# A change to a kernel

A Trainium2 kernel in Tile for eight cores. Each change is traced through the code before it is run; then its result is given, and at the end why.

## The inputs

From the reference program:

~~~python
D_MODEL = 1024
BATCH = 1
SEQ = 512
DEPTH = 2
GRID_W = 64
CTX_LEN = 256
N_EVEN = (DEPTH + 1) // 2
N_ODD = DEPTH // 2
LAST_EVEN = (DEPTH - 1) - (DEPTH - 1) % 2
EPS = 1e-6
N_MOD = 9
D_FF = 2816
A_HEADS = D_MODEL // 256
A_HEAD_DIM = 64
A_V_DIM = 2 * A_HEAD_DIM
A_WIDTH = A_HEADS * A_V_DIM
Q_BLOCK = 128
ROPE_BASE = 10000.0
ROPE_FREQS = A_HEAD_DIM // 4
B_GROUPS = D_MODEL // 256
B_GROUP_CH = 128
B_WIDTH = B_GROUPS * B_GROUP_CH
B_CHUNK = 128
Q_COLS = A_HEADS * 2 * A_HEAD_DIM
K_COLS = A_HEADS * 2 * A_HEAD_DIM
V_COLS = A_HEADS * A_V_DIM
Z_COLS = 2 * B_WIDTH
IN_COLS = Q_COLS + K_COLS + V_COLS + Z_COLS
MIX_WIDTH = A_WIDTH + B_WIDTH
C_GROUPS = 4
C_GROUP_CH = D_MODEL // C_GROUPS
kernel_name = "hybrid_diffattn_gmlp_fnet_macaron_dit"
_first_inputs = setup_float32
_narrow_inputs = setup_float32
~~~

The reference program's inputs, by name, type and shape, before any split over the cores:

~~~text
x: bfloat16 [1, 512, 1024]
c: bfloat16 [1, 1024]
ctx: bfloat16 [1, 256, 1024]
c_ctx: bfloat16 [1024]
ada_w: bfloat16 [2, 1024, 9216]
ada_b: bfloat16 [2, 9216]
ffn_w_gu: bfloat16 [2, 2, 1024, 5632]
ffn_w_down: bfloat16 [2, 2, 2816, 1024]
mix_w_in: bfloat16 [1, 1024, 2560]
mix_w_out: bfloat16 [1, 1024, 1024]
diff_lambda: bfloat16 [1, 4, 64]
diff_subln_g: bfloat16 [1, 128]
sgu_norm_g: bfloat16 [1, 4, 128]
sgu_norm_b: bfloat16 [1, 4, 128]
sgu_w: bfloat16 [1, 4, 128, 128]
sgu_b: bfloat16 [1, 4, 128]
fourier_w_out: bfloat16 [1, 1024, 1024]
fourier_b_out: bfloat16 [1, 1024]
final_norm_g: bfloat16 [1024]
~~~

## The kernel

This version passes the check below. Parts that the changes do not touch are left out, as marked.

~~~python
import math
import ml_dtypes
import numpy as np
import concourse.bass as bass
from concourse import mybir
BF = mybir.dt.bfloat16
F32 = mybir.dt.float32
I32 = mybir.dt.int32
ALU = mybir.AluOpType
ACT = mybir.ActivationFunctionType
AX = mybir.AxisListType
ET = mybir.EngineType
GROUPS = [list(range(8))]
EPS = 1e-6
KT = 8
HID = 352
W = 16
LAM_INIT = 0.8 - 0.6 * math.exp(0.0)
GELU_A = 0.044715
GELU_C = math.sqrt(2.0 / math.pi)
def input_shard_spec():
    ab = ("core_a", "core_b")
    return {
        "sgu_w": (None, ab, None, None),
        "sgu_norm_g": (None, ab, None),
        "sgu_norm_b": (None, ab, None),
        "sgu_b": (None, ab, None),
    }
def _own_rows(r):
    return np.array([c * 128 + r * 16 + i for c in range(4) for i in range(16)])
def _rope_tables():
    l = np.arange(512)
    pos = np.stack([l // 64, l % 64], 0).astype(np.float64)
    inv = 10000.0 ** (-np.arange(16) / 16.0)
    ang = np.zeros((64, 512))
    for d in range(64):
        ang[d] = pos[d // 32] * inv[d % 16]
    ang = np.concatenate([ang, ang], 0)
    full = np.stack([np.cos(ang), np.sin(ang)], 1)
    half = np.zeros((2, 128, 2, 256))
    for s in range(2):
        for g in range(2):
            c = 2 * g + s
            half[s, :, :, g * 128:(g + 1) * 128] = full[:, :, c * 128:(c + 1) * 128]
    return full.astype(ml_dtypes.bfloat16), half.astype(ml_dtypes.bfloat16)
def _perm():
    p = np.zeros((128, 128), np.float32)
    for m in range(128):
        if (m % 32) < 16:
            p[m + 16, m] = -1.0
        else:
            p[m - 16, m] = 1.0
    return p
def _dft_tables():
    n = np.arange(256)
    a = 2 * np.pi * np.outer(n, n) / 256
    s = math.sqrt(1.0 / math.sqrt(512 * 256))
    ch = np.stack([np.cos(a), -np.sin(a)], 1) * s
    ch = ch.reshape(2, 128, 2, 256).transpose(1, 0, 2, 3)
    l = np.arange(512)
    b = 2 * np.pi * np.outer(l, l) / 512
    out = np.zeros((8, 128, 4, 2, 64))
    for r in range(8):
        rows = _own_rows(r)
        for t in range(4):
            lp = np.arange(128) + t * 128
            out[r, :, t, 0] = np.cos(b[np.ix_(lp, rows)])
            out[r, :, t, 1] = np.sin(b[np.ix_(lp, rows)])
    out *= s
    return ch.astype(ml_dtypes.bfloat16), out.astype(ml_dtypes.bfloat16)
def kernel(tc, ins, outs):
    nc = tc.nc
    out = outs[0]
    dve, act, pe, sync, pool = nc.vector, nc.scalar, nc.tensor, nc.sync, nc.gpsimd
    bfc = lambda a: np.ascontiguousarray(a).astype(ml_dtypes.bfloat16)
    ident_d = nc.inline_tensor(bfc(np.eye(128)), name="c_ident")
    perm_d = nc.inline_tensor(bfc(_perm()), name="c_perm")
    rfull, rhalf = _rope_tables()
    ropek_d = nc.inline_tensor(rfull, name="c_ropek")
    ropeq_d = nc.inline_tensor(rhalf, name="c_ropeq")
    dch, dseq = _dft_tables()
    dch_d = nc.inline_tensor(dch, name="c_dftc")
    dseq_d = nc.inline_tensor(dseq, name="c_dftl")
    with (
        tc.sbuf_pool(name="cst", bufs=1) as cst,
        tc.sbuf_pool(name="wts", bufs=1) as wts,
        tc.sbuf_pool(name="wff", bufs=2) as wff,
        tc.sbuf_pool(name="xch", bufs=1) as xch,
        tc.sbuf_pool(name="wk", bufs=2) as wk,
        tc.psum_pool(name="ps", bufs=6) as psp,
        tc.psum_pool(name="pl", bufs=2) as plp,
        tc.manual_schedule(engines={ET.PE, ET.Pool, ET.DVE, ET.Activation, ET.SP}),
    ):
        def psum(shape, dt=F32):
            return psp.tile(shape, dt, name="b", tag="b")
        def plong(shape, dt=F32):
            return plp.tile(shape, dt, name="h", tag="h")
        def after(ld, trig):
            if trig is not None:
                tc.add_manual_dep(
                    ld.ins, trig.ins.name,
                    mybir.DependencyInfo(mybir.DependencyClass.Sync, mybir.DependencyReason.DATA),
                    reason="pace",
                )
            return ld
        def warm(n):
            ps = psum([128, 512])
            for i in range(n):
                pe.matmul(ps[:].rearrange("p (a b) -> p a b", a=4), ones_ms[:], ones_ms[:].unsqueeze(1).to_broadcast([128, 4, 128]), start=(i == 0), stop=(i == n - 1))
        def bc(ap, w):
            return ap.unsqueeze(2).to_broadcast([ap.shape[0], ap.shape[1], w])
        def xpair(name):
            return xch.tile([128, 2, 8, 128], BF, name=name, tag="x4k", bufs=12)
        def xbufs(name, n):
            ps = [xpair(f"{name}{i}") for i in range(n // 2)]
            return [ps[i // 2][:, i % 2] for i in range(n)]
        cvec = cst.tile([16, 128], BF, name="cvec")
        act.dma_start(out=cvec[0:8, :], in_=ins["c"][0, :].rearrange("(k p) -> k p", p=128))
        act.dma_start(out=cvec[8:16, :], in_=ins["c_ctx"][:].rearrange("(k p) -> k p", p=128))
        ident = cst.tile([128, 128], BF, name="ident")
        act.dma_start(out=ident[:], in_=ident_d[:, :])
        pid = nc.sync.partition_id()
        half = nc.tensor.partition_id() % 2
        head = pid // 2
        xrow = cst.tile([128, 1024], BF, name="xrow", tag="t2")
        xsrc = ins["x"][0].rearrange("(c r) d -> c r d", c=4)
        sync.dma_start(out=xrow[0:64, :], in_=xsrc[:, bass.ds(pid * 16, 16), :])
        csrc = ins["ctx"][0].rearrange("(c r) d -> c r d", c=2)
        sync.dma_start(out=xrow[64:96, :], in_=csrc[:, bass.ds(pid * 16, 16), :])
        ada0 = wts.tile([128, 8, 1152], BF, name="ada0", tag="ada")
        a0f = ada0[:].rearrange("p a b -> p (a b)")
        def ada_load(l, col, n, name, wt, trig=None, parts=1):
            bt = cst.tile([1, n], BF, name=name + "b")
            src = ins["ada_w"][l, :, bass.ds(pid * n + col, n)].rearrange("(t p) n -> p t n", p=128)
            for q in range(len(trig) if isinstance(trig, list) else parts):
                sl = slice(q * 8 // parts, (q + 1) * 8 // parts)
                tr = trig[q] if isinstance(trig, list) else trig
                after(sync.dma_start(out=wt[:, sl, :], in_=src[:, sl, :]), tr)
            after(sync.dma_start(out=bt[:], in_=ins["ada_b"][l:l + 1, bass.ds(pid * n + col, n)]), trig[0] if isinstance(trig, list) else trig)
            return wt, bt
        adaA = ada_load(0, 0, 384, "adaA", a0f[:, 0:3072].rearrange("p (a b) -> p a b", a=8))
        def ffn_tiles():
            return (wff.tile([128, 8, 2, HID], BF, name="gu"), wff.tile([128, 3, 1024], BF, name="dn"))
        def load_gu(wt, l, f, hf, trig=None, lo=0, hi=8):
            after(sync.dma_start(
                out=wt[0][:, lo:hi, hf, :],
                in_=ins["ffn_w_gu"][l, f, lo * 128:hi * 128, bass.ds(pid * HID + hf * 2816, HID)].rearrange("(t p) n -> p t n", p=128)), trig)
        def load_dn(wt, l, f, trig=None):
            wd = ins["ffn_w_down"][l, f, bass.ds(pid * HID, HID), :]
            after(sync.dma_start(out=wt[1][:, 0:2, :], in_=wd[0:256, :].rearrange("(t p) n -> p t n", p=128)), trig)
            after(sync.dma_start(out=wt[1][0:96, 2, :], in_=wd[256:352, :]), trig)
        ffn1 = ffn_tiles()
        load_gu(ffn1, 0, 0, 0)
        load_gu(ffn1, 0, 0, 1, None, 0, 6)
        ones_ms = cst.tile([128, 128], BF, name="ones_ms")
        pool.memset(ones_ms[:], 1.0 / 1024)
        lamv = cst.tile([128, 2, 2], F32, name="lamv")
        pool.memset(lamv[:], 1.0)
        dmy = cst.tile([128, 2], F32, name="dmy")
        ones_r = cst.tile([1, 128], BF, name="ones_r")
        pool.memset(ones_r[:], 1.0)
        e_hi = float(np.float32(ml_dtypes.bfloat16(EPS)))
        epsr = cst.tile([1, 2, 128], BF, name="epsr")
        pool.memset(epsr[:, 0, :], e_hi)
        pool.memset(epsr[:, 1, :], EPS - e_hi)
        def square(xv, w):
            sq = wk.tile([128, 8, w], BF, name=f"sq{w}")
            act.activation(out=sq[:], in_=xv, func=ACT.Square)
            return sq
        def mean_sq(sq, w):
            ps = psum([128, w])
            for k in range(KT):
                pe.matmul(ps[:], ones_ms[:], sq[:, k, :], start=(k == 0), stop=False)
            pe.matmul(ps[:], epsr[0:1, 0, :], ones_r[0:1, 0:w], start=False, stop=False)
            pe.matmul(ps[:], epsr[0:1, 1, :], ones_r[0:1, 0:w], start=False, stop=True)
            return ps
        def weave(*gens):
            gens = list(gens)
            while gens:
                for g in list(gens):
                    if next(g, gens) is gens:
                        gens.remove(g)
        def rsqrt83_g(v, shape):
            n = shape[1]
            y = wk.tile(shape, F32, name=f"rs_y{n}")
            t = wk.tile(shape, F32, name=f"rs_t{n}")
            dve.tensor_scalar(out=y[:].bitcast(I32), in0=v.bitcast(I32), scalar1=-0.5, scalar2=1597463007.0,
                              op0=ALU.mult, op1=ALU.add)
            yield
            dve.tensor_tensor(out=t[:], in0=y[:], in1=v, op=ALU.mult)
            yield
            dve.tensor_tensor(out=t[:], in0=t[:], in1=y[:], op=ALU.mult)
            yield
            dve.scalar_tensor_tensor(out=t[:], in0=t[:], scalar=-10.0 / 3.0, in1=t[:], op0=ALU.add, op1=ALU.mult)
            yield
            dve.scalar_tensor_tensor(out=y[:], in0=t[:], scalar=5.0, in1=y[:], op0=ALU.add, op1=ALU.mult)
            return y
        def rsqrt83(v, shape):
            out = []
            def run():
                out.append((yield from rsqrt83_g(v, shape)))
            weave(run())
            return out[0]
        class Norm:
            def __init__(self, xv, w, sc, sh, outv):
                self.xv, self.w, self.sc, self.sh, self.outv = xv, w, sc, sh, outv
            def scale(self):
                self.xs = wk.tile([128, 8, self.w], F32, name=f"xs{self.w}")
                dve.tensor_tensor(out=self.xs[:], in0=self.xv, in1=bc(self.sc, self.w), op=ALU.mult)
            def square(self):
                self.sq = square(self.xv, self.w)
            def finish_g(self):
                w = self.w
                y = yield from rsqrt83_g(mean_sq(self.sq, w)[:], [128, w])
                yb = y[:].unsqueeze(1).to_broadcast([128, 8, w])
                yield
                if self.sh is None:
                    dve.tensor_tensor(out=self.outv, in0=self.xs[:], in1=yb, op=ALU.mult)
                else:
                    dve.tensor_tensor(out=self.xs[:], in0=self.xs[:], in1=yb, op=ALU.mult)
                    yield
                    dve.tensor_tensor(out=self.outv, in0=self.xs[:], in1=bc(self.sh, w), op=ALU.add)
            def finish(self):
                weave(self.finish_g())
        def prep(src, add, mul, name):
            t = cst.tile([128, 8], F32, name=name)
            dve.tensor_scalar(out=t[:], in0=src, scalar1=mul, scalar2=add, op0=ALU.mult, op1=ALU.add)
            return t[:]
        R38 = 3.0 / 8.0
        scale1 = lambda src, name: prep(src, R38, R38, name)
        class Block:
            def __init__(self, cc):
                self.cc, self.i = cc, 0
            def send(self, dst, src, **k):
                cc = self.cc
                sem = cc.sems[self.i]
                self.i += 1
                inc = cc.remote_dma_broadcast_einops(dst, src, remote_sem=sem, **k)
                cc.wait_inc(sem, inc, acquire=[dst])
                return cc.last_trigger
            def gather(self, dst, src, pat="R p f -> S p R f", **sizes):
                return self.send(dst, src, repeat=pat, sizes=sizes or None)
            def a2a(self, dst, src):
                return self.send(dst, src, rearrange="R p S f -> S p R f")
        def ada_mm(wb, ntile, nv, name, later=False):
            wt, bt = wb
            mine = cst.tile([128, ntile, nv], F32, name=f"mine{name}")
            ps = psum([128, ntile, nv])
            for t in range(ntile):
                for k in range(KT):
                    pe.matmul(ps[:, t, :], wt[:, k, t * 128:(t + 1) * 128], scT[:, 0:nv, k], start=(k == 0), stop=False)
                pe.matmul(ps[:, t, :], bt[0:1, t * 128:(t + 1) * 128], ones_r[0:1, 0:nv], start=False, stop=True)
            def copy():
                dve.tensor_copy(out=mine[:], in_=ps[:])
                return mine
            return copy if later else copy()
        def ada(blk, wb, ntile, nv, name, ev):
            mine = ada_mm(wb, ntile, nv, name)
            t = blk.gather(ev[:], mine[:].rearrange("p a b -> p (a b)"))
            return ev[:].rearrange("p r (t v) -> p (r t) v", v=nv), t
        xT = cst.tile([128, 8, 64], F32, name="xT")
        cT = cst.tile([128, 8, 32], F32, name="cT")
        xcol = lambda c: xT[:, :, c * W:(c + 1) * W]
        acts = {}
        sent = {}
        def up(key, wt, evf, hts, later=False):
            gu = wt[0]
            if key not in acts:
                acts[key] = wk.tile([128, 3, 128], BF, name="actT", bufs=3)
            a = acts[key]
            fin = []
            for ht in hts:
                m = 128 if ht < 2 else 96
                ps = psum([128, 2, 128])
                for hf in range(2):
                    for k in range(KT):
                        pe.matmul(ps[0:m, hf, :].rearrange("p (r w) -> p r w", w=W), gu[:, k, hf, ht * 128:ht * 128 + m], evf(k),
                                  start=(k == 0), stop=(k == KT - 1))
                def evac(ht=ht, m=m, ps=ps):
                    s = wk.tile([128, 128], BF, name="sil", bufs=3)
                    act.activation(out=s[0:m, :], in_=ps[0:m, 0, :], func=ACT.Silu)
                    dve.tensor_tensor(out=a[0:m, ht, :], in0=s[0:m, :], in1=ps[0:m, 1, :], op=ALU.mult)
                if later:
                    fin.append(evac)
                else:
                    evac()
            return fin
        class Down:
            def __init__(self, blk, key, wt, rcv):
                self.blk, self.dn, self.a, self.rcv = blk, wt[1], acts.pop(key), rcv
                self.snd = wk.tile([128, 8, 8, W], BF, name="snd", bufs=2)
            def half(self, b):
                ps = psum([128, 4, 128])
                for j in range(4):
                    mt = b * 4 + j
                    for t in range(3):
                        kk = 128 if t < 2 else 96
                        pe.matmul(ps[:, j, :], self.dn[0:kk, t, mt * 128:(mt + 1) * 128], self.a[0:kk, t, :], start=(t == 0), stop=(t == 2))
                act.activation(out=self.snd[:, :, b * 4:b * 4 + 4, :], in_=ps[:].rearrange("p j (s w) -> p s j w", w=W), func=ACT.Copy)
            def send(self):
                return self.blk.a2a(self.rcv, self.snd[:].rearrange("p s k w -> p s (k w)"))
        class Post:
            def __init__(self, rcv, xv, gate, sc, sh, ship, on_pe=False):
                self.rcv, self.xv, self.gate, self.ship, self.on_pe = rcv, xv, gate, ship, on_pe
                self.hh = wk.tile([128, 8, W], BF, name="hh", bufs=3)
                self.norm = Norm(xv, W, sc, sh, self.hh[:])
            def a_g(self):
                t = wk.tile([128, 8, W], F32, name="red")
                if self.on_pe:
                    ps = psum([128, 128])
                    for r in range(8):
                        pe.matmul(ps[:], ident[:], self.rcv[:, r, :], start=(r == 0), stop=(r == 7))
                    src = ps
                else:
                    src = wk.tile([128, 128], F32, name="redr")
                    dve.tensor_reduce(out=src[:], in_=self.rcv.rearrange("p r f -> p f r"), axis=AX.X, op=ALU.add)
                    yield
                dve.tensor_tensor(out=t[:], in0=src[:].rearrange("p (k w) -> p k w", w=W), in1=bc(self.gate, W), op=ALU.mult)
                yield
                dve.tensor_tensor(out=self.xv, in0=self.xv, in1=t[:], op=ALU.add)
                yield
                self.norm.scale()
            def a(self):
                weave(self.a_g())
            def b(self):
                self.norm.square()
            def c(self):
                self.norm.finish()
                return self.ship(self.hh)
            def all(self):
                self.a()
                self.b()
                return self.c()
        def shipper(blk, dst):
            return lambda hh: blk.gather(dst, hh[:].rearrange("p k w -> p (k w)"))
        pend = []
        def step(key, wt, rhs, dn=None, post=None, defer=False):
            t = None
            up(key, wt, rhs, [0])
            p = pend.pop() if pend else None
            if p:
                p.norm.finish()
            if dn:
                dn.half(0)
            if post:
                post.a()
            if dn:
                dn.half(1)
                t = dn.send()
            if p:
                sent[key - 1] = p.ship(p.hh)
            up(key, wt, rhs, [1])
            if post:
                post.b()
            up(key, wt, rhs, [2])
            if post and defer:
                pend.append(post)
            elif post:
                sent[key] = post.c()
            return t
        evA = xch.tile([128, 8, 6], F32, name="evA")
        evB1 = xch.tile([128, 8, 4], F32, name="evB1")
        ej0 = xpair("ej0")[:].rearrange("p a r (k w) -> p a r k w", w=W)
        ej = [None] + [xpair(f"ej{j}")[:].rearrange("p a b c -> p (a b c)").rearrange("p (r k w) -> p r k w", r=8, k=8) for j in (1, 2)]
        hev = [xpair(f"hev{j}")[:].rearrange("p a r (k w) -> p a r k w", w=W) for j in range(3)]
        rcv1 = xbufs("rcv1_", 6)
        outsA = [evA[:], evB1[:], ej0] + ej[1:] + hev + rcv1
        with tc.collective(replica_groups=GROUPS, shared_outs=outsA, sems=18, stream="a") as cc:
            A = Block(cc)
            scv = cst.tile([16, 128], BF, name="scv")
            act.activation(out=scv[:], in_=cvec[:], func=ACT.Silu)
            pt = psum([128, 16], BF)
            pe.transpose(pt[:], scv[:], ident[0:16, 0:16])
            scT = cst.tile([128, 2, 8], BF, name="scT")
            dve.tensor_copy(out=scT[:].rearrange("p a b -> p (a b)"), in_=pt[:])
            ptx = psum([128, 8, 96], BF)
            for k in range(KT):
                pe.transpose(ptx[:, k, :], xrow[0:96, k * 128:(k + 1) * 128], ident[0:96, 0:96])
            dve.tensor_copy(out=xT[:, :, 0:32], in_=ptx[:, :, 0:32])
            sq0 = square(xT[:, :, 0:32], 32)
            act.activation(out=xT[:, :, 32:64], in_=ptx[:, :, 32:64], func=ACT.Copy)
            act.activation(out=cT[:], in_=ptx[:, :, 64:96], func=ACT.Copy)
            xn0 = cst.tile([128, 2, 8, W], BF, name="xn0")
            y0 = rsqrt83(mean_sq(sq0, 32)[:], [128, 32])
            mA, tA = ada(A, adaA, 3, 2, "A", evA)
            load_gu(ffn1, 0, 0, 1, tA, 6, 8)
            for c in range(2):
                dve.tensor_tensor(out=xn0[:, c], in0=xcol(c), in1=y0[:, c * W:(c + 1) * W].unsqueeze(1).to_broadcast([128, 8, W]), op=ALU.mult)
            for c in range(2):
                trig = A.gather(ej0[:, c].rearrange("p r k w -> p r (k w)"), xn0[:, c].rearrange("p k w -> p (k w)"))
            warm(6)
            load_dn(ffn1, 0, 0, trig)
            adaB1 = ada_load(0, 3072, 256, "adaB1", a0f[:, 3072:5120].rearrange("p (a b) -> p a b", a=8), trig)
            sh_x, sh_c = mA[:, 0:8, 0], mA[:, 0:8, 1]
            sc_x = scale1(mA[:, 8:16, 0], "sc1x")
            shx = cst.tile([128, 8], F32, name="shx")
            dve.tensor_copy(out=shx[:], in_=sh_x)
            sc_c = scale1(mA[:, 8:16, 1], "sc1c")
            g_x = prep(mA[:, 16:24, 0], 0.0, 0.5, "g1x")
            g_c = prep(mA[:, 16:24, 1], 0.0, 0.5, "g1c")
            evmt = cst.tile([128, 2, 8, 8, W], BF, name="evm", tag="t4")
            evm = [evmt[:, c] for c in range(2)]
            def mod0(c):
                for k in range(KT):
                    o, i = evm[c][:, :, k, :], ej0[:, c, :, k, :]
                    if k % 3 == 1:
                        act.activation(out=o, in_=i, func=ACT.Identity, scale=sc_x[:, k:k + 1], bias=shx[:, k:k + 1])
                    else:
                        dve.tensor_scalar(out=o, in0=i, scalar1=sc_x[:, k:k + 1], scalar2=shx[:, k:k + 1], op0=ALU.mult, op1=ALU.add)
            nj = []
            for j, (xv, sc, sh) in enumerate([(xT[:, :, 32:64], sc_x, sh_x), (cT[:], sc_c, sh_c)]):
                hj = cst.tile([128, 8, 32], BF, name=f"hj{j}")
                nj.append((Norm(xv, 32, sc, sh, hj[:]), hj))
            def send_j(j):
                nj[j][0].finish()
                return A.gather(ej[j + 1].rearrange("p r k w -> p r (k w)"), nj[j][1][:].rearrange("p k w -> p (k w)"))
            def rhs1(n):
                if n < 2:
                    return lambda k: evm[n][:, :, k, :]
                return lambda k: ej[n // 2][:, :, k, (n % 2) * W:(n % 2 + 1) * W]
            views1 = [xcol(c) for c in range(4)] + [cT[:, :, 0:W], cT[:, :, W:2 * W]]
            gates1 = [g_x] * 4 + [g_c] * 2
            mods = {}
            def post1(n):
                sfx = "x" if n < 4 else "c"
                dst = hev[n // 2][:, n % 2].rearrange("p r k w -> p r (k w)")
                return Post(rcv1[n], views1[n], gates1[n], mods["sc2" + sfx], mods["sh2" + sfx], shipper(A, dst), n >= 4)
            w_in = wts.tile([128, 8, 5, 128], BF, name="w_in", tag="win")
            w_out = wts.tile([128, 8, 1024], BF, name="w_out", tag="wo")
            ropek = cst.tile([128, 2, 512], BF, name="ropek")
            ropeq = cst.tile([128, 2, 256], BF, name="ropeq")
            perm = cst.tile([128, 128], BF, name="perm")
            lamt = cst.tile([128, 4, 64], BF, name="lamt")
            sublng = cst.tile([128, 1], BF, name="sublng")
            sgug = cst.tile([128, 1], BF, name="sgug")
            sgubB = cst.tile([128, 128], BF, name="sgubB")
            sgubs = cst.tile([1, 128], BF, name="sgubs")
            sguw = cst.tile([128, 128], BF, name="sguw")
            ffn2 = ffn_tiles()
            def load_win(j, trig):
                after(sync.dma_start(out=w_in[:, :, j, :], in_=ins["mix_w_in"][0, :, bass.ds(head * 128 + j * 512, 128)].rearrange("(t p) n -> p t n", p=128)), trig)
            def load_wout(q, trig):
                after(sync.dma_start(out=w_out[:, q * 2:q * 2 + 2, :], in_=ins["mix_w_out"][0, q * 256:(q + 1) * 256, :].rearrange("(t p) n -> p t n", p=128)), trig)
            qT = cst.tile([128, 256], BF, name="qT")
            kT = cst.tile([128, 768], BF, name="kT")
            vrow = cst.tile([128, 6, 128], BF, name="vrow")
            gT = cst.tile([128, 2, 2, 128], BF, name="gT")
            def pair(k, j):
                return hev[j][:, :, :, k, :]
            def qrhs(k, j):
                return hev[j][:, bass.ds(half, 1), :, k, :]
            def proj(j, rhs, out):
                for k in range(KT):
                    pe.matmul(out, w_in[:, k, j, :], rhs(k), start=(k == 0), stop=(k == KT - 1))
            class Rope:
                def __init__(self, blk, rhs, n, table, dst, scale=1.0):
                    self.scale = scale
                    self.ps = psum([128, n])
                    proj(blk, rhs, self.ps[:])
                    self.n, self.dst, self.table = n, dst, table
                def mul(self):
                    n = self.n
                    self.t = wk.tile([128, 2, 256], BF, name="rt", bufs=3)
                    dve.tensor_tensor(out=self.t[:, :, 0:n], in0=self.ps[:].unsqueeze(1).to_broadcast([128, 2, n]), in1=self.table, op=ALU.mult)
                def finish(self):
                    ps = psum([128, self.n])
                    pe.matmul(ps[:], ident[:], self.t[:, 0, 0:self.n], start=True, stop=False)
                    pe.matmul(ps[:], perm[:], self.t[:, 1, 0:self.n], start=False, stop=True)
                    act.activation(out=self.dst, in_=ps[:], func=ACT.Copy, scale=self.scale)
            class Values:
                def __init__(self, j):
                    self.j = j
                    ps = psum([128, 256])
                    proj(2, lambda k: pair(k, j), ps[:])
                    self.vt = wk.tile([128, 256], BF, name="vt", bufs=3)
                    act.activation(out=self.vt[:], in_=ps[:], func=ACT.Copy)
                def finish(self):
                    pv = psum([128, 2, 128], BF)
                    for c in range(2):
                        pe.transpose(pv[:, c, :], self.vt[:, c * 128:(c + 1) * 128], ident[:])
                    dst = vrow[:, 2 * self.j:2 * self.j + 2, :]
                    if self.j == 2:
                        act.activation(out=dst, in_=pv[:], func=ACT.Copy)
                    else:
                        dve.tensor_copy(out=dst, in_=pv[:])
            def kx(j):
                return Rope(1, lambda k: pair(k, j), 256, ropek[:, :, j * 256:(j + 1) * 256], kT[:, j * 256:(j + 1) * 256])
            def qx(j):
                return Rope(0, lambda k: qrhs(k, j), 128, ropeq[:, :, j * 128:(j + 1) * 128], qT[:, j * 128:(j + 1) * 128], -0.125)
            class Gelu:
                def __init__(self, j):
                    self.j = j
                    ps = psum([128, 2, 128])
                    proj(4, lambda k: qrhs(k, j), ps[:, 0, :])
                    proj(3, lambda k: qrhs(k, j), ps[:, 1, :])
                    self.ps = ps
                    self.x = wk.tile([128, 2, 128], F32, name="gx")
                    self.z = wk.tile([128, 2, 128], F32, name="gz")
                def start(self):
                    act.activation(out=self.x[:], in_=self.ps[:], func=ACT.Copy)
                    act.activation(out=self.z[:], in_=self.ps[:], func=ACT.Square, scale=math.sqrt(GELU_A))
                    pool.tensor_tensor(out=self.z[:], in0=self.z[:], in1=self.x[:], op=ALU.mult)
                    pool.tensor_tensor(out=self.z[:], in0=self.z[:], in1=self.x[:], op=ALU.add)
                def tanh(self):
                    act.activation(out=self.z[:], in_=self.z[:], func=ACT.Tanh, scale=GELU_C)
                    pool.tensor_tensor(out=self.z[:], in0=self.z[:], in1=self.x[:], op=ALU.mult)
                    pool.tensor_tensor(out=gT[:, self.j], in0=self.z[:], in1=self.x[:], op=ALU.add)
            tr = {}
            mod0(0)
# ... lines 510 to 543 left out
            tr[2] = step(3, ffn1, rhs1(3), Down(A, 2, ffn1, rcv1[2]), post1(1))
            after(sync.dma_start(out=lamt[:].rearrange("p a b -> p (a b)"), in_=ins["diff_lambda"][0].rearrange("a b -> (a b)").unsqueeze(0).to_broadcast([128, 256])), sent[3])
            after(sync.dma_start(out=sublng[:], in_=ins["diff_subln_g"][0].unsqueeze(1)), sent[3])
            after(sync.dma_start(out=sgug[:], in_=ins["sgu_norm_g"][0, 0].unsqueeze(1)), sent[3])
            after(sync.dma_start(out=sgubB[:], in_=ins["sgu_norm_b"][0, 0].unsqueeze(0).to_broadcast([128, 128])), sent[3])
            after(sync.dma_start(out=sgubs[:], in_=ins["sgu_b"][0, 0].unsqueeze(0)), sent[3])
            after(sync.dma_start(out=sguw[:], in_=ins["sgu_w"][0, 0]), sent[3])
            adaB2t = wts.tile([128, 8, 512], BF, name="adaB2t")
# ... lines 552 to 572 left out
            sguwT = cst.tile([128, 128], BF, name="sguwT")
# ... lines 574 to 578 left out
            sguT = cst.tile([128, 128], F32, name="sguT")
# ... lines 580 to 589 left out
            ada1 = wts.tile([128, 8, 1152], BF, name="ada1", tag="ada")
# ... lines 591 to 603 left out
            lprod = cst.tile([128, 2, 64], F32, name="lprod")
            dve.tensor_tensor(out=lprod[:], in0=lamt[:, 0::2, :], in1=lamt[:, 1::2, :], op=ALU.mult)
            lsum = cst.tile([128, 2], F32, name="lsum")
            dve.tensor_reduce(out=lsum[:], in_=lprod[:], axis=AX.X, op=ALU.add)
            lexp = cst.tile([128, 2], F32, name="lexp")
            pat = cst.tile([128, 4, 512], BF, name="pat", tag="t4")
            za = cst.tile([128, 4], F32, name="za")
            ma = cst.tile([128, 4], F32, name="ma")
            psa = {}
            def score_mm(j):
                g, m = j // 2, j % 2
                psa[j] = psum([128, 512])
                pe.matmul(psa[j][:], qT[m * 64:(m + 1) * 64, g * 128:(g + 1) * 128], kT[m * 64:(m + 1) * 64, 0:512], start=True, stop=True)
            def score_a(j):
                dve.tensor_reduce(out=ma[:, j:j + 1], in_=psa[j][:], axis=AX.X, op=ALU.min)
                act.activation(out=pat[:, j, :], in_=psa[j][:], func=ACT.Exp, bias=ma[:, j:j + 1], scale=-1.0, accum_out=za[:, j:j + 1])
            paT = []
            def trans_a(g, copy):
                pt = psum([128, 2, 4, 128], BF)
                for m in range(2):
                    for kc in range(4):
                        pe.transpose(pt[:, m, kc, :], pat[:, g * 2 + m, kc * 128:(kc + 1) * 128], ident[:])
                t = cst.tile([128, 2, 4, 128], BF, name=f"paT{g}")
                copy(t, pt)
                paT.append(t)
# ... lines 629 to 631 left out
        evB2 = xch.tile([128, 8, 4], F32, name="evB2")
        ysr = xch.tile([128, 8, 2, W], BF, name="ysr")
        yar = xch.tile([128, 8, 2, W], BF, name="yar")
        evL1 = xch.tile([128, 8, 9], F32, name="evL1")
# ... lines 636 to 639 left out
        def evr(ev):
            return lambda k: ev[:, :, k * W:(k + 1) * W]
        with tc.collective(replica_groups=GROUPS, shared_outs=outsB, sems=16, stream="b") as cc:
            B = Block(cc)
# ... lines 644 to 650 left out
            mb = cst.tile([128, 4], F32, name="mb")
# ... lines 652 to 662 left out
            mx = cst.tile([128, 4], F32, name="mx")
            dve.tensor_tensor(out=mx[:], in0=mb[:], in1=ma[:], op=ALU.min)
            dma_ = cst.tile([128, 4], F32, name="dmx")
            dve.tensor_tensor(out=dma_[:], in0=mx[:], in1=ma[:], op=ALU.subtract)
            alp = cst.tile([128, 4], F32, name="alp")
            zb = cst.tile([128, 4], F32, name="zb")
            pb = cst.tile([128, 4, 256], BF, name="pb", tag="t2")
            poa = plong([128, 4, 128])
            ptb = []
            pbT = cst.tile([128, 4, 2, 128], BF, name="pbT")
            def exp_b(j):
                act.activation(out=pb[:, j, :], in_=psb[j % 2][:, j // 2, :], func=ACT.Exp, bias=mx[:, j:j + 1], scale=-1.0, accum_out=zb[:, j:j + 1])
            def trans_b(g):
                ptb.append(psum([128, 2, 2, 128], BF))
                for m in range(2):
                    for kc in range(2):
                        pe.transpose(ptb[g][:, m, kc, :], pb[:, 2 * g + m, kc * 128:(kc + 1) * 128], ident[:])
            def values_a(g):
                for m in range(2):
                    for kc in range(4):
                        pe.matmul(poa[:, g * 2 + m, :], paT[g][:, m, kc, :], vrow[:, kc, :], start=(kc == 0), stop=(kc == 3))
# ... lines 684 to 694 left out
            for g in range(2):
                dve.scalar_tensor_tensor(out=lamv[:, g, 1:2], in0=lexp[:, 1:2], scalar=-LAM_INIT, in1=lexp[:, 0:1], op0=ALU.add, op1=ALU.subtract)
            values_a(0)
            trans_b(1)
# ... lines 699 to 701 left out
            zz = cst.tile([128, 4], F32, name="zz")
            fb = cst.tile([128, 4], F32, name="fb")
            fa = cst.tile([128, 4], F32, name="fa")
            dve.tensor_tensor(out=zz[:], in0=za[:], in1=alp[:], op=ALU.mult)
            dve.tensor_tensor(out=zz[:], in0=zz[:], in1=zb[:], op=ALU.add)
            dve.reciprocal(out=fb[:], in_=zz[:])
            dve.tensor_tensor(out=fb[:], in0=fb[:], in1=lamv[:].rearrange("p a b -> p (a b)"), op=ALU.mult)
            dve.tensor_tensor(out=fa[:], in0=fb[:], in1=alp[:], op=ALU.mult)
            oo = cst.tile([128, 2, 128], F32, name="oo")
# ... lines 711 to 718 left out
            for g in range(2):
                j = g * 2
                dve.scalar_tensor_tensor(out=oo[:, g, :], in0=poa[:, j + 1, :], scalar=fa[:, j + 1:j + 2], in1=oo[:, g, :], op0=ALU.mult, op1=ALU.add)
            for m in range(2):
                for g in range(2):
                    j = g * 2 + m
                    dve.scalar_tensor_tensor(out=oo[:, g, :], in0=pob[g][:, m, :], scalar=fb[:, j:j + 1], in1=oo[:, g, :], op0=ALU.mult, op1=ALU.add)
            copyB2 = ada_mm(adaB2, 4, 1, "B2", True)
            mB2 = evB2[:].rearrange("p r t -> p (r t)")
# ... lines 728 to 730 left out
            vgs = cst.tile([128, 2, 128], F32, name="vgs")
            act.activation(out=vgs[:], in_=pg[:], func=ACT.Copy)
            warm(4)
            oss = cst.tile([128, 2], F32, name="oss")
            ojunk = cst.tile([128, 2, 128], F32, name="ojunk")
            for g in range(2):
                act.activation(out=ojunk[:, g, :], in_=oo[:, g, :], func=ACT.Square, accum_out=oss[:, g:g + 1])
            st = cst.tile([128, 2, 6], F32, name="lnst")
            ag = cst.tile([128, 2, 2], F32, name="lnag")
# ... lines 740 to 743 left out
            ov = cst.tile([128, 4], F32, name="ov")
            dve.tensor_scalar(out=ov[:, 2:4], in0=ag[:, :, 1], scalar1=4.0 * EPS, scalar2=None, op0=ALU.add)
            dve.tensor_scalar(out=ov[:, 0:2], in0=oss[:], scalar1=1.0 / 128, scalar2=EPS, op0=ALU.mult, op1=ALU.add)
            oy = rsqrt83(ov[:], [128, 4])
            pL1 = plong([128, 9, 1])
            def ada_l1(k0):
                for k in range(k0, k0 + 4):
                    for t in range(9):
                        pe.matmul(pL1[:, t, :], ada1[:, k, t * 128:(t + 1) * 128], scT[:, 0:1, k], start=(t == 0 and k == 0), stop=False, skip_group_check=True)
                for t in range(9 if k0 else 0):
                    pe.matmul(pL1[:, t, :], adaL1[1][0:1, t * 128:(t + 1) * 128], ones_r[0:1, 0:1], start=False, stop=(t == 8), skip_group_check=True)
            yn = cst.tile([128, 2, 128], BF, name="yn")
            for g in range(2):
                dve.tensor_scalar(out=yn[:, g, :], in0=oo[:, g, :], scalar1=oy[:, g:g + 1], scalar2=None, op0=ALU.mult)
            subg = cst.tile([128, 1], F32, name="subg")
            dve.tensor_scalar(out=subg[:], in0=sublng[:], scalar1=(1.0 - LAM_INIT) * R38, scalar2=None, op0=ALU.mult)
            py = psum([128, 2, 128], BF)
            for g in range(2):
                pe.transpose(py[:, g, :], yn[:, g, :], ident[:])
            yas = cst.tile([128, 8, 2, W], BF, name="yas")
# ... lines 764 to 766 left out
            lnx = cst.tile([128, 2, 128], BF, name="lnx")
            for c in range(2):
                dve.tensor_scalar(out=lnx[:, c, :], in0=vgs[:, c, :], scalar1=ag[:, c, 0:1], scalar2=oy[:, 2 + c:3 + c], op0=ALU.subtract, op1=ALU.mult)
            sgugf = cst.tile([128, 1], F32, name="sgugf")
            dve.tensor_scalar(out=sgugf[:], in0=sgug[:], scalar1=0.5 * R38, scalar2=None, op0=ALU.mult)
            psx = psum([128, 2, 128])
            for c in range(2):
                pe.matmul(psx[:, c, :], lnx[:, c, :], sguwT[:], start=True, stop=True)
            mixd = cst.tile([128, 2, 128], F32, name="mixd")
            dve.scalar_tensor_tensor(out=mixd[:], in0=psx[:], scalar=sgugf[:, 0:1], in1=sguT[:].unsqueeze(1).to_broadcast([128, 2, 128]), op0=ALU.mult, op1=ALU.add)
            yss = cst.tile([128, 8, 2, W], BF, name="yss")
            dve.tensor_tensor(out=yss[:].rearrange("p r c w -> p c r w"), in0=mixd[:].rearrange("p c (r w) -> p c r w", w=W),
# ... lines 779 to 798 left out
            class Mixed:
                def __init__(self, blk, ps, g, lo, n, sc, sh, dst):
                    self.ps, self.g, self.lo, self.n, self.w, self.sc, self.sh, self.blk, self.dst = ps, g, lo, n, n * W, sc, sh, blk, dst
                    self.xv = xT[:, :, lo * W:(lo + n) * W]
                def m(self):
                    self.t = wk.tile([128, 8, self.w], F32, name=f"rsd{self.w}", bufs=32 // self.w)
                    dve.tensor_tensor(out=self.t[:], in0=self.ps[:, :, self.lo * W:self.lo * W + self.w], in1=bc(self.g, self.w), op=ALU.mult)
                def a(self):
                    dve.tensor_tensor(out=self.xv, in0=self.xv, in1=self.t[:], op=ALU.add)
                    self.sq = square(self.xv, self.w)
                def scale(self):
                    self.xs = wk.tile([128, 8, self.w], F32, name=f"xs{self.w}")
                    dve.tensor_tensor(out=self.xs[:], in0=self.xv, in1=bc(self.sc, self.w), op=ALU.mult)
                def mean(self):
                    self.ms = mean_sq(self.sq, self.w)
                def c(self):
                    y = rsqrt83(self.ms[:], [128, self.w])
                    dve.tensor_tensor(out=self.xs[:], in0=self.xs[:], in1=y[:].unsqueeze(1).to_broadcast([128, 8, self.w]), op=ALU.mult)
                    hh = wk.tile([128, self.n, 8, W], BF, name=f"hh{self.n}", bufs=3 - self.n)
                    dve.tensor_tensor(out=hh[:].rearrange("p c k w -> p k c w"), in0=self.xs[:].rearrange("p k (c w) -> p k c w", w=W),
                                      in1=self.sh.unsqueeze(2).unsqueeze(3).to_broadcast([128, 8, self.n, W]), op=ALU.add)
                    for c in range(self.n):
                        t = self.blk.gather(self.dst[self.lo + c], hh[:, c].rearrange("p k w -> p (k w)"))
                    return t
# ... lines 823 to 842 left out
            mineL1 = cst.tile([128, 9, 1], F32, name="mineL1")
# ... lines 844 to 846 left out
            wfo = wts.tile([128, 8, 1024], BF, name="wfo", tag="wo")
            def load_wfo(q, trig):
                after(sync.dma_start(out=wfo[:, q * 2:q * 2 + 2, :], in_=ins["fourier_w_out"][0, q * 256:(q + 1) * 256, :].rearrange("(t p) n -> p t n", p=128)), trig)
# ... lines 850 to 861 left out
            def post2(c):
                return Post(rcv2[c], xcol(c), mods["g3"], m1["sc1"], m1["sh1"], shipper(B, ev3[c]), c >= 2)
# ... lines 864 to 882 left out
            p3.a()
            dn = Down(None, 0, ffn3, None)
            dn.half(0)
            p3.b()
# ... lines 887 to 892 left out
        fou = wts.tile([128, 2560], BF, name="fou", tag="win")
# ... lines 894 to 896 left out
        bout = cst.tile([1, 1024], BF, name="bout")
        finr = cst.tile([8, 128], BF, name="finr")
        ffn4 = ffn_tiles()
        with tc.collective(replica_groups=GROUPS, shared_outs=outsC, sems=12, stream="a") as cc:
            C = Block(cc)
            def row_send(dst, trail=None):
                def ship(hh):
                    ps = psum([128, 128], BF)
                    pe.transpose(ps[:], hh[:].rearrange("p k w -> p (k w)"), ident[:])
                    hr = wk.tile([128, 128], BF, name="hr")
                    act.activation(out=hr[:], in_=ps[:], func=ACT.Copy)
                    return blk_of[0].gather(dst, hr[:], "R (k w) f -> S (R w) k f", k=8, w=W)
                return ship
            blk_of = [C]
            def post3(c):
                return Post(rcv3[c], xcol(c), m1["g1"], m1["sc2"], m1["sh2"], row_send(hrw[c]), c >= 2)
            pf = []
            def seq(t):
                if not pf:
                    pf.extend([plong([128, 4, 128]), plong([128, 4, 128])])
                for ft in range(8):
                    pe.matmul(pf[ft // 4][:, ft % 4, :], hrw[t][:, ft, :], dftl[:, t].rearrange("p a b -> p (a b)"),
                              start=(t == 0 and ft % 4 == 0), stop=(t == 3 and ft % 4 == 3), skip_group_check=True)
# ... lines 920 to 943 left out
            fgf = cst.tile([128, 8], F32, name="fgf")
            p2.norm.finish()
            dve.tensor_scalar(out=fgf[:], in0=pfg[:], scalar1=R38, scalar2=None, op0=ALU.mult)
            seq(0)
            p3.a()
# ... lines 949 to 963 left out
            fT = cst.tile([128, 8, 64], BF, name="fT")
# ... lines 965 to 986 left out
        with tc.collective(replica_groups=GROUPS, shared_outs=rcv4 + fe, sems=8, stream="b") as cc:
            E = Block(cc)
            blk_of[0] = E
            def post4(c):
                ship = row_send(fe[c])
                def done(hh):
                    ship(hh)
                    sync.dma_start(out=out[0, c * 128:(c + 1) * 128, :], in_=fe[c].rearrange("p a b -> p (a b)"))
                return Post(rcv4[c], xcol(c), m1["g3"], fgf[:], None, done, c >= 2)
            step(1, ffn4, evr(ev4[1]), Down(E, 0, ffn4, rcv4[0]))
            step(2, ffn4, evr(ev4[2]), Down(E, 1, ffn4, rcv4[1]), post4(0), True)
# ... lines 998 to 1013 left out
~~~

## The check

Each version is built for the chip and then run in the instruction-level simulator with its race detector on. The run must end, and the outputs must be finite and agree with the reference within bounds. A version can fail by a data race, a semaphore race, a deadlock, NaN or inf, wrong values, a read of memory that it has not written, or a refusal by the build. The simulator fills memory that was never written with NaN and refuses most reads of bytes that still belong to an earlier tile. Tile gives a tile its slot at its first write; tiles of one tag take their slots in the order in which the code first writes them, while other ready work may be reordered; a deadlock over slots is found when the kernel is built.

## Change 1, to the kernel above

~~~diff
--- before.py
+++ after.py
@@ -181,19 +181,9 @@
                     if next(g, gens) is gens:
                         gens.remove(g)
         def rsqrt83_g(v, shape):
-            n = shape[1]
-            y = wk.tile(shape, F32, name=f"rs_y{n}")
-            t = wk.tile(shape, F32, name=f"rs_t{n}")
-            dve.tensor_scalar(out=y[:].bitcast(I32), in0=v.bitcast(I32), scalar1=-0.5, scalar2=1597463007.0,
-                              op0=ALU.mult, op1=ALU.add)
+            y = wk.tile(shape, F32, name=f"rs_y{shape[1]}")
+            nc.gpsimd.tensor_scalar(out=y[:], in0=v, scalar1=-0.5, scalar2=None, op0=ALU.pow)
             yield
-            dve.tensor_tensor(out=t[:], in0=y[:], in1=v, op=ALU.mult)
-            yield
-            dve.tensor_tensor(out=t[:], in0=t[:], in1=y[:], op=ALU.mult)
-            yield
-            dve.scalar_tensor_tensor(out=t[:], in0=t[:], scalar=-10.0 / 3.0, in1=t[:], op0=ALU.add, op1=ALU.mult)
-            yield
-            dve.scalar_tensor_tensor(out=y[:], in0=t[:], scalar=5.0, in1=y[:], op0=ALU.add, op1=ALU.mult)
             return y
         def rsqrt83(v, shape):
             out = []
@@ -226,7 +216,7 @@
             t = cst.tile([128, 8], F32, name=name)
             dve.tensor_scalar(out=t[:], in0=src, scalar1=mul, scalar2=add, op0=ALU.mult, op1=ALU.add)
             return t[:]
-        R38 = 3.0 / 8.0
+        R38 = 1.0
         scale1 = lambda src, name: prep(src, R38, R38, name)
         class Block:
             def __init__(self, cc):
~~~

### Trace

1. The diff, hunk by hunk.
 - Hunk 1, `rsqrt83_g`: removes the `[128, n]` tile `t` (names `rs_t{n}`) and five VectorE instructions with four yields between them. One instruction remains, `nc.gpsimd.tensor_scalar(out=y[:], in0=v, scalar1=-0.5, scalar2=None, op0=ALU.pow)`, followed by one yield. The tile `y` keeps its name `rs_y{n}`, its shape and its pool `wk`.
 - Hunk 2: `R38` goes from 3/8 to 1.0. It reaches `scale1`, `subg`, `sgugf` and `fgf` in the printed lines.

2. Arithmetic of the removed code. The seed is `y ≈ v^-0.5`, taken from the bits. `t = y*v*y` is about 1. Then `(t - 10/3)*t` is about -7/3, and `(t + 5)*y` is about (8/3)·y. The old function therefore returned 8/3 of the inverse root, and consumers compensated with 3/8. The new function returns the inverse root itself, so its factor should be 1.0.

3. Does every printed consumer carry exactly one `R38`?
 - `y0` feeds `xn0`, which is gathered to `ej0`; `mod0` applies `sc_x = scale1(...)`, which is R38·(1+scale): `prep` gives src·mul + add with both equal to R38. One factor.
 - `Norm.scale` multiplies by `sc`, and `finish_g` multiplies by `y`. `sc_x` and `sc_c` come from `scale1`, and `post4` passes `fgf`, which carries `scalar1=R38`.
 - `oy[:, 0:2]` goes into `yn`, and `subg` carries `(1.0 - LAM_INIT) * R38`.
 - `oy[:, 2:4]` goes into `lnx`, and `sgugf` carries `0.5 * R38`.
 In these places the two hunks agree. Lines building other scales, such as `mods["sc2x"]`, are left out and are not relied on here.

4. Control flow. `weave` drives each generator with `next(g, gens)`, and a generator that ends yields the default `gens`, so it is removed. `rsqrt83_g` now has one yield and then `return y`. In `rsqrt83`, `run()` does `out.append((yield from rsqrt83_g(v, shape)))`: the first `next` issues the pow and yields, the second returns `y`, appends it and ends. `out[0]` exists. In `finish_g`, `y = yield from ...` receives the tile in the same way. The Python still builds the intended sequence.

5. Slots. `t` is gone, so `wk` shrinks and no other tag changes. `y` is first written by the pow and read by VectorE multiplies afterwards; Tile derives the dependency from the tile accesses, across engines as well. The removed instructions had no hand-written waits attached. `ET.Pool` is already in the `manual_schedule` engine set, and `Gelu.start` already puts work on `pool`. No wait for this data is left to the author.

6. Operand placement of the new instruction: where does `v` live at each call? Take the first call in program order:
 `y0 = rsqrt83(mean_sq(sq0, 32)[:], [128, 32])`.
 `mean_sq` begins `ps = psum([128, w])` and ends `return ps`. `psum` is `psp.tile(shape, dt, name="b", tag="b")`, and `psp` is `tc.psum_pool(name="ps", bufs=6)`. With w = 32, `v` is a `[128, 32]` F32 view of a PSUM tile, 128 bytes per partition within one bank. The writers are eight `pe.matmul` calls over `ones_ms` and two over `epsr`, all into that bank.

7. The engine. The old first instruction was `dve.tensor_scalar(... in0=v.bitcast(I32) ...)`, and its third operand use was `in1=v`, both on VectorE, which does have a PSUM read path. The new instruction names `nc.gpsimd` explicitly, so there is no `nc.any` choice that could route it elsewhere. Is there a copy to SBUF between `mean_sq` and the pow? No line places one: `mean_sq(self.sq, w)[:]` goes straight in as `v`, and `in0=v` is used unchanged. The Trainium skill's page "PSUM — Partial Sum Buffer" states that GpSimd can neither read nor write PSUM, and that any GpSimd operation with a PSUM operand fails the back end's verifier. This is therefore a refusal of the instruction, decided from its operands, and not a matter of timing or data.

8. Other calls, for extent.
 - `Norm.finish_g`: `rsqrt83_g(mean_sq(self.sq, w)[:], [128, w])`, with w = 16 in `Post` and 32 for `nj`. The operand is PSUM each time.
 - `Mixed.c`: `rsqrt83(self.ms[:], [128, self.w])`, where `self.ms = mean_sq(...)`. PSUM again.
 - `oy = rsqrt83(ov[:], [128, 4])`: `ov` is a `cst` SBUF tile, written in columns 0:2 and 2:4 by two `dve.tensor_scalar` instructions before the call. This one call has legal operand memory.
 The illegal form is thus met at the first use and repeats for nearly every norm.

9. Could the values have been wrong as well, had the read been possible? `v` is a mean of squares plus EPS, made by two epsilon rows, so the base of the power is positive, and -0.5 gives a finite inverse root. For `ov`, EPS or 4·EPS is added to non-negative quantities. No NaN source appears on this path. Whether GpSimd's `tensor_scalar` accepts `ALU.pow` the Trainium skill does not say; it does not affect the finding, because the input operand already breaks a rule.

10. Bank collisions or races: a GpSimd read of the bank after TensorE's writes would be ordered by Tile's tracking, so neither a race nor a collision comes ahead of the refusal. Deadlock: removing `t` releases slots only, and the pow depends on matmuls that precede it in program order.

11. Weighing. The rescaling hunk is consistent with the replaced mathematics in all printed places, and the generator protocol survives. What decides is the engine change: `nc.gpsimd.tensor_scalar` with `in0` a PSUM tile, from the very first `rsqrt83` call. It is certain on every schedule, since no scheduling choice alters the operand. The forecast is that the build refuses the kernel over a GpSimd instruction that accesses PSUM, before any value is computed.

Verdict before the run: the build refuses it (chance of passing: 3 in 100).

### Result

The version was refused by the build.

~~~text
AssertionError: tensor_scalar on nc.gpsimd: op0=pow and op1=bypass must each be one of bypass, add, subtract, mult, max, min, is_equal, is_gt, is_ge, is_le, is_lt, the Pool engine's TENSOR_SCALAR op set (neuron-cc: NCC_IXCG966 "Instruction engine check failed (Pool)"; a bit-vector op pair is a Vector-engine-only form there, NCC_IBIR766). not_equal and the bit-vector ops run on nc.vector.tensor_scalar; divide, pow, mod and abs_max on neither engine's tensor_scalar
~~~

## Trying a fix

The message refuses the operation, not the operand's memory: `tensor_scalar on nc.gpsimd` was given `op0=pow`, while `op1=bypass` stands for `scalar2=None` and is allowed. Change 1's line in `rsqrt83_g` set it off, first reached from `y0 = rsqrt83(mean_sq(sq0, 32)[:], [128, 32])`. The message bars pow from VectorE's `tensor_scalar` too, so swapping the engine alone is no cure. The PSUM operand named in step 7 is a second fault at that line, since `mean_sq` returns a PSUM tile. A repair must supply the unscaled inverse root on engines that read PSUM, because `R38` is now 1.0. A `Sqrt` ACTIVATE into `y`, then `dve.reciprocal`, does so, and inside the helper it serves every call. No other printed line uses pow.

~~~diff
--- before.py
+++ after.py
@@ -183,6 +183,7 @@
         def rsqrt83_g(v, shape):
             y = wk.tile(shape, F32, name=f"rs_y{shape[1]}")
-            nc.gpsimd.tensor_scalar(out=y[:], in0=v, scalar1=-0.5, scalar2=None, op0=ALU.pow)
+            act.activation(out=y[:], in_=v, func=ACT.Sqrt)
             yield
+            dve.reciprocal(out=y[:], in_=y[:])
             return y
         def rsqrt83(v, shape):
~~~

ScalarE reads the PSUM tile or `ov`, writes `y` in SBUF, and VectorE inverts it in place, so neither the refused operation nor GpSimd's PSUM access remains. `v` is positive, and the printed consumers carry a factor of 1.0. Slots of `rs_y` are unchanged. The risks are a left-out line that still compensates for 8/3, the extra ScalarE instruction in the manual order, and table switches. Passing is likely. Chance of passing: 88 in 100.

The patched version passed the check.

The run confirms that the build accepts the `Sqrt` and the reciprocal and that the outputs agree with the reference; it was not run on a chip. The patch cures the fault and gives up GpSimd as the engine of the root. "A repair must supply the unscaled inverse root on engines that read PSUM" is too strong: only the read of `v` needs such an engine, since a copy in SBUF could serve another. The forecast's risk from left-out lines was a guess.

## Why change 1 failed

The rule that decides comes from the message: an operation must belong to the set of the instruction that carries it, on the engine that carries it. Before the change the same lines used only `mult` and `add` in VectorE's `tensor_scalar`, and VectorE can read the PSUM tile `v`. The build stopped at the operation, so the operand fault was never reported; the patched version contains neither.

On a chip. The build refuses this version, so no program exists and nothing reaches a chip.

The trace in hindsight. The forecast of a refusal was right, but it was reached by a wrong cause: step 7 made the PSUM operand decide, while the message reports the operation.
Step 9, "it does not affect the finding", is false: the operation that it set aside is the finding.
Step 11, "over a GpSimd instruction that accesses PSUM", is false as the reported reason.
Step 8 sets the `ov` call apart as the one with legal operand memory. That is true of its memory, but its operation is refused too, so the illegal form is met at every call and not at "nearly every norm".
Step 7 also miscounts: the removed code reads `v` twice, as `in0` of the first instruction and as `in1` of the second, so `in1=v` is not a "third operand use".
The PSUM fault of step 7 rests on the skill page and was not run by itself; the patched version lacks it. Step 3 left unseen scales aside; the passing run supports the factor 1.0.

To carry over. When an instruction is given a new operation or moves to another engine, check the operation against that instruction's own list on that engine, separately from whether the engine can reach the operand's memory: the message bars `pow` from `tensor_scalar` on both engines and names no operand's memory.
